# A change to a kernel

A Trainium2 kernel in Tile for eight cores. Each change is traced through the code before it is run; then its result is given, and at the end why.

## The inputs

From the reference program:

~~~python
D_MODEL = 1024
BATCH = 1
SEQ = 512
DEPTH = 1
ATT_PATTERNS = ((128, 1), (512, 4), (2048, 16))
ATT_GROUPS = len(ATT_PATTERNS)
ATT_HEADS = 8
ATT_HEAD_DIM = 64
ATT_WIDTH = ATT_HEADS * ATT_HEAD_DIM
ATT_BLOCK = 128
RWKV_WIDTH = D_MODEL
RWKV_HEAD_DIM = 64
RWKV_HEADS = RWKV_WIDTH // RWKV_HEAD_DIM
DECAY_LORA = 64
AAA_LORA = 64
GATE_LORA = 160
D_FF = 2816
CONV_WIDTH = 3
N_BRANCHES = 2
ATT_IN = ATT_GROUPS * 3 * ATT_WIDTH
RWKV_IN = 3 * RWKV_WIDTH + DECAY_LORA + AAA_LORA + GATE_LORA
GATE_IN = N_BRANCHES * D_MODEL
N_IN = ATT_IN + RWKV_IN + GATE_IN
RMS_EPS = 1e-6
GN_EPS = 64e-5
kernel_name = 'hybrid_dilated_attn_rwkv7_convffn_adaln'
_drawn_inputs = setup_float32
def setup_float32(seed: int = 0) -> dict:
    key = jax.random.key(0)
    ks = iter(jax.random.split(key, 32))
    f32 = jnp.float32
    L, D, C = DEPTH, D_MODEL, RWKV_WIDTH
    def nrm(shape, scale):
        return jax.random.normal(next(ks), shape, f32) * scale
    ramp = (jnp.arange(C, dtype=f32) / (C - 1)) ** 0.85
    inputs = {}
    inputs['x'] = nrm((BATCH, SEQ, D), 1.0)
    inputs['c'] = nrm((BATCH, D), 1.0)
    inputs['w_ada'] = nrm((L, D, 6 * D), 0.3 * D ** -0.5)
    inputs['b_ada'] = nrm((L, 6 * D), 0.02)
    inputs['norm1_w'] = 1.0 + nrm((L, D), 0.05)
    inputs['w_in'] = nrm((L, D, N_IN), D ** -0.5)
    inputs['b_gate'] = nrm((L, GATE_IN), 0.1)
    inputs['mu_shift'] = jax.random.uniform(next(ks), (L, RWKV_IN), f32)
    inputs['w0'] = -6.5 + 5.0 * ramp + nrm((L, C), 0.1)
    inputs['w2'] = nrm((L, DECAY_LORA, C), 0.1 * DECAY_LORA ** -0.5)
    inputs['a0'] = nrm((L, C), 0.1)
    inputs['a2'] = nrm((L, AAA_LORA, C), AAA_LORA ** -0.5)
    inputs['g2'] = nrm((L, GATE_LORA, C), GATE_LORA ** -0.5)
    inputs['k_k'] = 0.85 + nrm((L, C), 0.05)
    inputs['k_a'] = 1.0 + nrm((L, C), 0.05)
    inputs['r_k'] = nrm((L, RWKV_HEADS, RWKV_HEAD_DIM), 0.1)
    inputs['lnx_w'] = 1.0 + nrm((L, C), 0.05)
    inputs['lnx_b'] = nrm((L, C), 0.02)
    inputs['w_att_out'] = nrm((L, ATT_WIDTH, D), ATT_WIDTH ** -0.5)
    inputs['w_rwkv_out'] = nrm((L, C, D), C ** -0.5)
    inputs['w_o'] = nrm((L, D, D), D ** -0.5)
    inputs['norm2_w'] = 1.0 + nrm((L, D), 0.05)
    inputs['w_up'] = nrm((L, D, 2 * D_FF), D ** -0.5)
    inputs['conv_w'] = nrm((L, CONV_WIDTH, 2 * D_FF), CONV_WIDTH ** -0.5)
    inputs['conv_b'] = nrm((L, 2 * D_FF), 0.02)
    inputs['w_down'] = nrm((L, D_FF, D), D_FF ** -0.5)
    inputs['norm_f_w'] = 1.0 + nrm((D,), 0.05)
    return inputs
def setup_float32(seed=0):
    import zlib
    import numpy as np
    out = dict(_drawn_inputs(seed))
    spreads = {}
    factors = {'b_ada': 3.007,
     'norm1_w': 5.862,
     'b_gate': 8.0,
     'w2': 64.0,
     'a0': 8.0,
     'k_k': 200.0,
     'k_a': 7.638,
     'lnx_w': 200.0,
     'lnx_b': 200.0,
     'norm2_w': 29.544,
     'conv_b': 64.0,
     'w0': 6.216}
    for name, (base, spread) in spreads.items():
        noise = np.random.default_rng([zlib.crc32(name.encode()), seed]).standard_normal(out[name].shape)
        drawn = base * np.exp(spread * noise) if base else spread * noise
        out[name] = __import__('jax').numpy.asarray(drawn.astype(out[name].dtype))
    for name, factor in factors.items():
        out[name] = (out[name] * factor).astype(out[name].dtype)
    return out
def setup_inputs():
    return {k: jnp.asarray(v).astype(jnp.bfloat16) for k, v in setup_float32(0).items()}
~~~

## The kernel

This version passes the check below. Parts that the changes do not touch are left out, as marked.

~~~python
import concourse.bass as bass
from concourse import mybir
BF = mybir.dt.bfloat16
F32 = mybir.dt.float32
AF = mybir.ActivationFunctionType
ALU = mybir.AluOpType
AX = mybir.AxisListType
PSUM = bass.MemoryType.PSUM
GROUPS = [list(range(8))]
ALL = ("core_a", "core_b", "hbm")
ATT_IN = 4608
LOW = ATT_IN + 3072
GATE = LOW + 288
NEG = -1.0e9
def input_shard_spec():
    s = {n: (None, ALL) for n in ("w0", "a0", "k_k", "k_a", "lnx_w", "lnx_b", "b_gate")}
    s["r_k"] = (None, ALL, None)
    s["w2"] = (None, None, ALL)
    s["a2"] = (None, None, ALL)
    s["g2"] = (None, None, ALL)
    s["w_down"] = (None, ALL, None)
    return s
def kernel(tc, ins, outs):
    nc = tc.nc
    pid = nc.partition_id()
    out = outs[0]
    V, S, P, T = nc.vector, nc.scalar, nc.gpsimd, nc.tensor
    mm = T.matmul
    def bc(ap, axis, n):
        a = ap.unsqueeze(axis)
        shp = list(a.shape)
        shp[axis] = n
        return a.to_broadcast(shp)
    with tc.sbuf_pool(name="sb", bufs=1) as sb, tc.tile_pool(name="wk", bufs=2) as wk, \
            tc.tile_pool(name="psa", bufs=4, space=PSUM) as psa, \
            tc.tile_pool(name="psr", bufs=4, space=PSUM) as psr:
        def pA():
            return psa.tile([128, 512], F32, name="pa", tag="pa")
# ... lines 39 to 75 stand in the diff
            nc.sync.dma_start(out=t[:], in_=w_in[0, :, bass.ds(off, n)].rearrange("(k p) c -> p k c", p=128))
            return t
        wlo = wload("wlo", LOW, 288, 0)
        wk_ = wload("wkk", ATT_IN + 1024, 128, 128)
        wr_ = wload("wrr", ATT_IN, 128, 128)
        wv_ = wload("wvv", ATT_IN + 2048, 128, 128)
        wat = sb.tile([128, 8, 9, 64], BF, name="wat", tag="wat")
        for gs in (0, 1, 2, 3, 4, 5, 6, 7, 8):
            nc.sync.dma_start(out=wat[:, :, gs, :], in_=w_in[0, :, bass.ds(pid * 64 + gs * 512, 64)].rearrange("(k p) c -> p k c", p=128))
        wg_ = wload("wgt", GATE, 256, 256)
        wad2 = sb.tile([128, 8, 512], BF, name="wad2", tag="wad2")
# ... lines 87 to 110 stand in the diff
        P.memset(bones[64:128, 64:128], 1.0)
        ones = sb.tile([128, 128], BF, name="ones")
        P.memset(ones[:], 1.0)
        i64 = sb.tile([128, 64], BF, name="i64")
        V.tensor_tensor(i64[:], ident[:, 0:64], ident[:, 64:128], op=ALU.add)
        cmat = sb.tile([128, 128], BF, name="cmat")
        V.scalar_tensor_tensor(cmat[:], bones[:], -1.0 / 64, ident[:], ALU.mult, ALU.add)
        def sel(t, pat, base, cm, fill, op=ALU.is_ge):
            P.affine_select(out=t, in_=t, compare_op=op, fill=fill, base=base, pattern=pat, channel_multiplier=cm)
        mNU = sb.tile([128, 64], BF, name="mNU")
        mNL = sb.tile([128, 64], BF, name="mNL")
        mIU = sb.tile([128, 64], BF, name="mIU")
        P.memset(mNU[:], -1.0)
        P.memset(mNL[:], -1.0)
        P.memset(mIU[:], 1.0)
        for h in range(2):
            r = slice(64 * h, 64 * h + 64)
            sel(mNU[r], [[1, 64]], -1, -1, 0.0)
            sel(mNL[r], [[-1, 64]], -1, 1, 0.0)
            sel(mIU[r], [[1, 64]], 0, -1, 0.0)
        lvl = {}
        for b in (1, 2, 4, 8, 16, 32):
            n = 64 // b
            m2 = wk.tile([128, 128], BF, name="m2", tag="m2")
            P.memset(m2[:], 0.0)
            v = m2[:].rearrange("p (n r) -> p n r", r=2 * b)[:, :, 0:b]
            P.memset(v, 1.0)
# ... lines 138 to 140 left out
            P.tensor_tensor(m[:], m2[:, 0:64], m2[:, 64:128], op=ALU.add)
# ... lines 142 to 144 left out
        P.memset(m2[:], 0.0)
        v = m2[:].rearrange("p (n r) -> p n r", r=2)[:, :, 1:2]
        P.memset(v, 1.0)
        sel(v, [[-2, 64], [0, 1]], 0, 1, 0.0, ALU.is_equal)
        P.tensor_tensor(lv1t[:], m2[:, 0:64], m2[:, 64:128], op=ALU.add)
        mC = sb.tile([128, 128], BF, name="mC")
        mCt = sb.tile([128, 128], BF, name="mCt")
        mB = sb.tile([128, 128], BF, name="mB")
        mBt = sb.tile([128, 128], BF, name="mBt")
        for t in (mC, mCt):
            P.memset(t[:], 0.0)
        sel(mC[:], [[-1, 128]], 0, 1, NEG)
        sel(mCt[:], [[1, 128]], 0, -1, NEG)
        e4 = sb.tile([4, 128], BF, name="e4")
        P.memset(e4[:], 0.0)
        sel(e4[:].rearrange("p (n r) -> p n r", r=4), [[0, 32], [-1, 4]], 0, 1, 1.0, ALU.not_equal)
        pe4 = pA()
        mm(pe4[:, 0:128], e4[:], e4[:], start=True, stop=True)
        V.tensor_scalar(mB[:], pe4[:, 0:128], -NEG, NEG, op0=ALU.mult, op1=ALU.add)
        V.tensor_tensor(mBt[:], mB[:], mCt[:], op=ALU.min)
        V.tensor_tensor(mB[:], mB[:], mC[:], op=ALU.min)
# ... lines 166 to 185 stand in the diff
            return every
        ad1 = ada(wad1, 2, "ad1")
        ada1 = sb.tile([128, 16], F32, name="ada1")
# ... lines 189 to 195 stand in the diff
        for a in range(4):
            j = wk.tile([128, 1024], BF, name="junk", tag="junk")
            if a % 2 == 0:
# ... lines 199 to 240 stand in the diff
            V.scalar_tensor_tensor(z[0:M, 1:512], ps[0:M, 0:511], mu[0:M, i:i + 1], z[0:M, 1:512], ALU.mult, ALU.add)
            return z
        zwa = shifted(lambda k: wlo[:, k, 0:128], 128, 3, "zwa")
        zk = shifted(lambda k: wk_[:, k, :], 128, 1, "zk")
        zr = shifted(lambda k: wr_[:, k, :], 128, 0, "zr")
        zv = shifted(lambda k: wv_[:, k, :], 128, 2, "zv")
        S.activation(zwa[0:64, :], zwa[0:64, :], AF.Tanh)
        pw = pR()
        mm(pw[:], w2a2[0:64, :], zwa[0:64, :], start=True, stop=True)
        pa_ = pR()
        mm(pa_[:], w2a2[64:128, :], zwa[64:128, :], start=True, stop=True)
        thw = sb.tile([128, 512], F32, name="thw", tag="thw")
        S.activation(thw[:], pw[:], AF.Tanh, scale=0.5, bias=hw0[:, 0:1])
        tha = sb.tile([128, 512], BF, name="tha")
        S.activation(tha[:], pa_[:], AF.Tanh, scale=0.5, bias=hw0[:, 1:2])
        CD = -0.5 * 0.6065306597126334
# ... lines 257 to 274 stand in the diff
        emL = sb.tile([128, 512], BF, name="emL")
        S.activation(emL[:], L[:], AF.Exp, scale=-1.0)
        kmod = sb.tile([128, 512], BF, name="kmod")
# ... lines 278 to 291 stand in the diff
        V.tensor_tensor(rt[:], c8(zr), eL[:, :, 1:65], op=ALU.mult)
        HR = [slice(0, 64), slice(64, 128)]
        def pair(dst, lhs, rhs, cs=range(8), start=True, stop=True):
            for c in cs:
                for h in range(2):
                    r = HR[h]
                    mm(dst(r, c), lhs(r, c), rhs(r, c), start=start, stop=stop)
        def c3(ps):
            return ps[:].rearrange("p (a b) -> p a b", b=64)
        def g3(t):
            return lambda r, c: t[r, c, :]
        def masked(l, r, m, nm):
            ps = pR()
            p3 = c3(ps)
            pair(lambda q, c: p3[q, c, :], g3(l), g3(r))
            t = sb.tile([128, 8, 64], BF, name=nm)
            V.tensor_tensor(t[:], p3, bc(m[:], 1, 8), op=ALU.mult)
            return t
        N = masked(bt, at, mNU, "Nu")
        D = masked(at, bt, mNL, "Dl")
        aT = sb.tile([128, 8, 128], BF, name="aT")
# ... lines 313 to 315 left out
        zv3 = c8(zv)
        def transposed(srcs):
            ps = psr.tile([128, 2, 8, 64], BF, name="pr", tag="pr")
            for i, s in enumerate(srcs):
                for c in range(8):
                    for h in range(2):
                        r = HR[h]
                        T.transpose(ps[r, i, c, :], s[r, c, :], ident[r, r])
            return ps
        p1 = transposed((zv3, kt))
        S.activation(vT[:], p1[:, 0, :, :], AF.Copy)
        S.activation(kT[:], p1[:, 1, :, :], AF.Copy)
        AkT = masked(kt, at, mNU, "AkT")
        p2 = transposed((at, bt))
        S.activation(aT[:, :, 0:64], p2[:, 0, :, :], AF.Copy, scale=-1.0)
        S.activation(bT[:], p2[:, 1, :, :], AF.Copy)
        AbR = masked(bt, rt, mIU, "AbR")
        AkR = masked(kt, rt, mIU, "AkR")
        i64b = bc(i64[:], 1, 8)
        Tm = wk.tile([128, 8, 64], BF, name="Tm", tag="Tm")
        Qm = wk.tile([128, 8, 64], BF, name="Qm", tag="Qm")
        V.tensor_tensor(Tm[:], D[:], bc(lvl[1][:], 1, 8), op=ALU.mult)
        V.tensor_tensor(Tm[:], Tm[:], i64b, op=ALU.add)
        V.tensor_tensor(Qm[:], N[:], bc(lv1t[:], 1, 8), op=ALU.mult)
        V.tensor_tensor(Qm[:], Qm[:], i64b, op=ALU.add)
        for b in (2, 4, 8, 16, 32):
# ... lines 342 to 344 left out
            for hf in range(2):
                cs = range(4 * hf, 4 * hf + 4)
                cl = slice(4 * hf, 4 * hf + 4)
                px = pR()
                x3 = px[:, 0:256].rearrange("p (a b) -> p a b", b=64)
                pair(lambda r, c: x3[r, c - 4 * hf, :], g3(N), g3(Tm), cs)
                V.tensor_tensor(X[:, cl, :], x3, bc(lvl[b][:], 1, 4), op=ALU.mult)
                pq = pR()
                q3 = pq[:, 0:256].rearrange("p (a b) -> p a b", b=64)
                for c in cs:
                    for h in range(2):
                        r = HR[h]
                        mm(q3[r, c - 4 * hf, :], X[r, c, :], Qm[r, c, :], start=True, stop=False)
                        mm(q3[r, c - 4 * hf, :], ident[r, r], Qm[r, c, :], start=False, stop=True)
                S.activation(Qn[:, cl, :], q3, AF.Copy)
                if b < 32:
                    pt = pR()
                    t3 = pt[:, 0:256].rearrange("p (a b) -> p a b", b=64)
                    pair(lambda r, c: t3[r, c - 4 * hf, :], g3(Qm), g3(X), cs)
                    V.tensor_tensor(Tn[:, cl, :], t3, Tm[:, cl, :], op=ALU.add)
            Tm, Qm = Tn, Qn
        pz = pR()
        z3 = c3(pz)
        pair(lambda r, c: z3[r, c, :], g3(AkT), g3(vT))
        S.activation(aT[:, :, 64:128], z3, AF.Copy)
        UW = sb.tile([128, 8, 128], BF, name="UW", tag="UW")
        for hf in range(2):
            pu = pR()
            u3 = pu[:].rearrange("p (a b) -> p a b", b=128)
            cs = range(4 * hf, 4 * hf + 4)
            pair(lambda r, c: u3[r, c - 4 * hf, :], g3(Qm), g3(aT), cs)
            if hf == 0:
                S.activation(UW[:, 0:4, :], u3, AF.Copy)
# ... lines 378 to 381 left out
        pm = pR()
# ... lines 383 to 385 left out
        V.tensor_tensor(MT[:], m3, i64b, op=ALU.add)
        pg = pR()
        G3 = c3(pg)
        for c in range(7):
            for h in range(2):
                r = HR[h]
                mm(G3[r, c, :], bT[r, c, :], W(r, c), start=True, stop=False)
                mm(G3[r, c, :], kT[r, c, :], vT[r, c, :], start=False, stop=True)
        pr2 = pR()
# ... lines 395 to 397 left out
        V.tensor_tensor(RT[:], r3, rt[:], op=ALU.add)
        Sb = sb.tile([128, 8, 64], BF, name="Sb")
        GP = sb.tile([128, 7, 64], F32, name="GP")
        V.tensor_tensor(GP[:], G3[:, 0:7, :], eL[:, 0:7, 64:65].to_broadcast([128, 7, 64]), op=ALU.mult)
        V.tensor_copy(Sb[:, 1, :], GP[:, 0, :])
        pch = pR()
        C3 = c3(pch)
        for c in range(1, 7):
            for h in range(2):
                r = HR[h]
                mm(C3[r, c, :], MT[r, c, :], Sb[r, c, :], start=True, stop=True)
            V.scalar_tensor_tensor(Sb[:, c + 1, :], C3[:, c, :], eL[:, c, 64:65], GP[:, c, :], ALU.mult, ALU.add)
        py = pR()
        y3 = c3(py)
        for c in range(8):
            for h in range(2):
                r = HR[h]
                mm(y3[r, c, :], W(r, c), AbR[r, c, :], start=(c == 0), stop=False)
                mm(y3[r, c, :], vT[r, c, :], AkR[r, c, :], start=False, stop=False)
                if c > 0:
                    mm(y3[r, c, :], Sb[r, c, :], RT[r, c, :], start=False, stop=(c == 7))
        zg0 = shifted(lambda k: wlo[:, k, 128:256], 128, 4, "zg0")
        zg1 = shifted(lambda k: wlo[:, k, 256:288], 32, 5, "zg1")
        S.activation(zg0[:], zg0[:], AF.Tanh, scale=0.5)
        S.activation(zg1[0:32, :], zg1[0:32, :], AF.Tanh, scale=0.5)
        V.tensor_scalar(zg0[:], zg0[:], 0.5, 0.5, op0=ALU.mult, op1=ALU.add)
        V.tensor_scalar(zg1[0:32, :], zg1[0:32, :], 0.5, 0.5, op0=ALU.mult, op1=ALU.add)
        pgt = pA()
        mm(pgt[:], g2[:, 0, :], zg0[:], start=True, stop=False)
        mm(pgt[:], g2[0:32, 1, :], zg1[0:32, :], start=False, stop=True)
        gsb = sb.tile([128, 512], BF, name="gsb")
        S.activation(gsb[:], pgt[:], AF.Copy)
        rk = sb.tile([128, 512], BF, name="rk")
        V.scalar_tensor_tensor(rk[:], zr[:], pvf[:, 6:7], kmod[:], ALU.mult, ALU.mult)
        pb = pA()
        mm(pb[:], bones[:], rk[:], start=True, stop=True)
        bon = sb.tile([128, 512], BF, name="bon")
        V.tensor_tensor(bon[:], pb[:], zv[:], op=ALU.mult)
        V.tensor_scalar(bon[:], bon[:], pvf[:, 5:6], None, op0=ALU.add)
        V.tensor_tensor(bon[:], bon[:], gsb[:], op=ALU.mult)
        V.tensor_scalar(gsb[:], gsb[:], pvf[:, 4:5], None, op0=ALU.mult)
        ysb = sb.tile([128, 512], BF, name="ysb")
        S.activation(ysb[:], py[:], AF.Copy)
        pc = pR()
        mm(pc[:], cmat[:], ysb[:], start=True, stop=True)
        ysq = sb.tile([128, 512], BF, name="ysq")
        S.activation(ysq[:], pc[:], AF.Square)
        pvr = pR()
        mm(pvr[:], bones[:], ysq[:], start=True, stop=True)
        rst = sb.tile([128, 512], F32, name="rst", tag="rn")
        S.activation(rst[:], pvr[:], AF.Ln, scale=1.0 / 64, bias=gneps[:, 0:1])
        S.activation(rst[:], rst[:], AF.Exp, scale=-0.5)
        orw = sb.tile([128, 512], BF, name="orw")
# ... lines 451 to 481 stand in the diff
        for ti, tl in enumerate(tiles):
            ps = pA()
            for j, (g, i, kk) in enumerate(tl):
                o = ps[:, 128 * j:128 * j + 128]
                mm(o, gsl(qa[0:64, g, :], g, i), gsl(ka[0:64, g, :], g, kk), start=True, stop=False)
                mm(o, ident[:], (mCt if ti == 1 else mB if ti == 3 else mC)[:], start=False, stop=True)
            n = len(tl)
            V.tensor_reduce(mx[:, 4 * ti + 4 - n:4 * ti + 4], ps[:, 0:128 * n].rearrange("p (a b) -> p a b", b=128), axis=AX.X, op=ALU.max)
        V.tensor_tensor(mx[:, 1:4], mx[:, 1:4], mx[:, 5:8], op=ALU.max)
        prow = [pA() for _ in range(3)]
# ... lines 492 to 498 stand in the diff
        V.tensor_scalar(qa[64:65, :, :], bc(mrow[64:65, :], 1, 3), -1.0, None, op0=ALU.mult)
        po = pA()
        pT = []
        for ti, tl in enumerate(tiles):
            ps = pA()
            for j, (g, i, kk) in enumerate(tl):
                o = ps[:, 128 * j:128 * j + 128]
                mm(o, gsl(ka[:, g, :], g, kk), gsl(qa[:, g, :], g, i), start=True, stop=False)
                mm(o, ident[:], (mC if ti == 1 else mBt if ti == 3 else mCt)[:], start=False, stop=True)
            n = len(tl)
            p = sb.tile([128, 4, 128], BF, name=f"pT{ti}")
            S.activation(p[:, 0:n, :], ps[:, 0:128 * n].rearrange("p (a b) -> p a b", b=128), AF.Exp)
            for j, (g, i, kk) in enumerate(tl):
                mm(gsl(po[:], g, i), va[:, 4 * g + kk, :], p[:, j, :], start=(ti == 0 and j == 0), stop=(ti == 3 and j == 3))
        den = sb.tile([64, 512], F32, name="den", tag="mrow")
        S.activation(den[:], po[64:128, :], AF.Ln)
        S.activation(den[:], den[:], AF.Exp, scale=-1.0)
# ... lines 516 to 537 stand in the diff
            wo.append(sb.tile([128, 2, 1024], BF, name=f"wo{q}", tag=("wad1", "wgt", "wlo", "wo3")[q]))
            nc.sync.dma_start(out=wo[q][:], in_=ins["w_o"][0, 256 * q:256 * q + 256, :].rearrange("(k p) c -> p k c", p=128))
        wup = sb.tile([128, 8, 2, 352], BF, name="wup", tag="wat")
        for hf in range(2):
            nc.sync.dma_start(out=wup[:, :, hf, :], in_=ins["w_up"][0, :, bass.ds(pid * 352 + hf * 2816, 352)].rearrange("(k p) c -> p k c", p=128))
# ... lines 543 to 548 stand in the diff
            T.transpose(pt[:, k, :], xo[:, 128 * k:128 * k + 128], ident[0:64, 0:64])
        V.tensor_copy(xoT[:], pt[:])
        orr = sb.tile([128, 8, 64], BF, name="orr")
        a2a(orr[:], orw[:].rearrange("p (s f) -> p s f", s=8), "R p S f -> S p R f")
        gflat = gtr[:].rearrange("p r t f -> p (r t) f")
        pya = pA()
        ya3 = c3(pya)
        for d in range(8):
            for k in range(8):
                mm(ya3[:, d, :], wao[:, k, 128 * d:128 * d + 128], oar[:, k, :], start=(k == 0), stop=(k == 7))
        za = sb.tile([128, 8, 64], BF, name="za", tag="at")
        V.scalar_tensor_tensor(za[:], gflat[:, 0:8, :], 1.0, ya3, ALU.add, ALU.mult)
        pyr = pR()
        yr3 = c3(pyr)
        for d in range(8):
            for k in range(8):
                mm(yr3[:, d, :], wro[:, k, 128 * d:128 * d + 128], orr[:, k, :], start=(k == 0), stop=(k == 7))
        zz = sb.tile([128, 8, 64], BF, name="zz", tag="bt")
        V.scalar_tensor_tensor(zz[:], gflat[:, 8:16, :], 1.0, yr3, ALU.add, ALU.mult)
        V.tensor_tensor(zz[:], zz[:], za[:], op=ALU.add)
        pw2 = pR()
        w3 = c3(pw2)
        for d in range(8):
# ... lines 572 to 589 stand in the diff
        h2a = sb.tile([128, 8, 8, 64], BF, name="h2a", tag="xt")
        with tc.collective(replica_groups=GROUPS, shared_outs=[h2a[:]], sems=1) as cc:
            (rs,) = cc.sems
            inc = cc.remote_dma_broadcast_einops(h2a[:], h2[:], remote_sem=rs, repeat="R p k f -> S p R k f")
            cc.wait_inc(rs, inc, acquire=[h2a[:]])
        x2h = sb.tile([128, 8, 64], BF, name="x2h", tag="rt")
        x2l = sb.tile([128, 8, 64], BF, name="x2l", tag="kn")
        P.tensor_copy(x2h[:], x2[:])
        P.tensor_tensor(x2l[:], x2[:], x2h[:], op=ALU.subtract)
        pf = [pR(), pR()]
        for d in range(8):
# ... lines 601 to 608 stand in the diff
            M = MS[m]
            u = []
            for hf in range(2):
                ps = pA()
# ... lines 613 to 627 stand in the diff
            fs = fsb[:, hf]
            fr = frb[:, hf]
            for d4 in range(4):
                d = 4 * hf + d4
                ps = pA()
                for m in range(3):
                    mm(ps[:], wdn[0:MS[m], m, 128 * d:128 * d + 128], act[0:MS[m], m, :], start=(m == 0), stop=(m == 2))
                src = ps[:].rearrange("p (s f) -> p s f", s=8)
                if d % 2 == 0:
                    S.activation(fs[:, :, d4, :], src, AF.Identity, scale=gt2[:, d:d + 1])
                else:
                    V.tensor_scalar(fs[:, :, d4, :], src, gt2[:, d:d + 1], None, op0=ALU.mult)
            a2a(fr, fs, "R p S d f -> S p R d f")
            for d4 in range(4):
                o = pf[hf][0:64, 128 * d4:128 * d4 + 128]
                for r in range(8):
                    mm(o, fr[:, r, d4, :], ident[:], start=False, stop=(r == 7 and d4 == 3))
        sf = sb.tile([64, 4], F32, name="sf")
        for hf in range(2):
            j = wk.tile([64, 512], BF, name="junkf", tag="junkf")
            S.activation(j[:], pf[hf][0:64, :], AF.Square, accum_out=sf[:, hf:hf + 1])
        P.tensor_tensor(sf[:, 2:3], sf[:, 0:1], sf[:, 1:2], op=ALU.add)
        P.tensor_scalar(sf[:, 2:3], sf[:, 2:3], 1.0 / 1024, 1e-6, op0=ALU.mult, op1=ALU.add)
        P.tensor_tensor(sf[:, 3:4], sf[:, 2:3], mhalf[0:64, 0:1], op=ALU.pow)
# ... lines 652 to 660 stand in the diff
~~~

## The check

Each version is built for the chip and then run in the instruction-level simulator with its race detector on. The run must end, and the outputs must be finite and agree with the reference within bounds. A version can fail by a data race, a semaphore race, a deadlock, NaN or inf, wrong values, a read of memory that it has not written, or a refusal by the build. The simulator fills memory that was never written with NaN and refuses most reads of bytes that still belong to an earlier tile. Tile gives a tile its slot at its first write; tiles of one tag take their slots in the order in which the code first writes them, while other ready work may be reordered; a deadlock over slots is found when the kernel is built.

## Change 1, to the kernel above

~~~diff
--- before.py
+++ after.py
@@ -39,37 +39,33 @@
         def pR():
             return psr.tile([128, 512], F32, name="pr", tag="pr")
         w_in = ins["w_in"]
-        crow = sb.tile([128, 8], BF, name="crow")
-        nc.sync.dma_start(out=crow[:], in_=ins["c"][0].rearrange("(t p) -> p t", p=128))
+        rowA = sb.tile([72, 128], BF, name="rowA")
+        nc.sync.dma_start(out=rowA[0:8, :], in_=ins["c"][0].rearrange("(t p) -> t p", p=128))
         wad1 = sb.tile([128, 8, 256], BF, name="wad1", tag="wad1")
         nc.sync.dma_start(out=wad1[:], in_=ins["w_ada"][0, :, bass.ds(pid * 256, 256)].rearrange("(k p) c -> p k c", p=128))
+        nc.sync.dma_start(out=rowA[8:16, :], in_=ins["norm1_w"][0].rearrange("(t p) -> t p", p=128))
+        nc.sync.dma_start(out=rowA[16:24, :], in_=ins["norm2_w"][0].rearrange("(t p) -> t p", p=128))
+        nc.sync.dma_start(out=rowA[24:72, :], in_=ins["b_ada"][0].rearrange("(t p) -> t p", p=128))
         xt = sb.tile([128, 4, 1024], BF, name="xt", tag="xt")
         xr = ins["x"][0].rearrange("(a p) d -> a p d", p=128)
         for a in range(4):
             nc.scalar.dma_start(out=xt[:, a, :], in_=xr[a])
-        def vec(name, ap, shape):
-            t = sb.tile(shape, BF, name=name)
-            nc.gpsimd.dma_start(out=t[:], in_=ap)
-            return t
-        n1w = vec("n1w", ins["norm1_w"][0].rearrange("(t p) -> p t", p=128), [128, 8])
-        bada = vec("bada", ins["b_ada"][0].rearrange("(t p) -> p t", p=128), [128, 48])
+        rowB = sb.tile([15, 128], BF, name="rowB")
+        V.memset(rowB[:], 0.0)
         mu_s = ins["mu_shift"][0]
-        mu3 = vec("mu3", mu_s[0:3072].rearrange("(t q) -> q t", t=3)[bass.ds(pid * 128, 128), :], [128, 3])
-        mul = sb.tile([128, 3], BF, name="mul")
-        P.memset(mul[:], 0.0)
-        nc.gpsimd.dma_start(out=mul[:, 0:2], in_=mu_s[3072:3328].rearrange("(t p) -> p t", p=128))
-        nc.gpsimd.dma_start(out=mul[0:32, 2:3], in_=mu_s[3328:3360].rearrange("(t p) -> p t", p=32))
-        pv = sb.tile([128, 8], BF, name="pv")
+        nc.scalar.dma_start(out=rowB[9:12, :], in_=mu_s[0:3072].rearrange("(t q) -> t q", t=3)[:, bass.ds(pid * 128, 128)])
+        nc.scalar.dma_start(out=rowB[12:14, :], in_=mu_s[3072:3328].rearrange("(t p) -> t p", p=128))
+        nc.scalar.dma_start(out=rowB[14:15, 0:32], in_=mu_s[3328:3360].rearrange("(t p) -> t p", p=32))
         for i, n in enumerate(("w0", "a0", "k_k", "k_a", "lnx_w", "lnx_b")):
-            nc.gpsimd.dma_start(out=pv[:, i:i + 1], in_=ins[n][0].rearrange("(t p) -> p t", p=128))
-        nc.gpsimd.dma_start(out=pv[:, 6:7], in_=ins["r_k"][0].rearrange("h e -> (h e)").rearrange("(t p) -> p t", p=128))
-        bg = vec("bg", ins["b_gate"][0].rearrange("(t p) -> p t", p=128), [128, 2])
+            nc.scalar.dma_start(out=rowB[i:i + 1, :], in_=ins[n][0].rearrange("(t p) -> t p", p=128))
+        nc.scalar.dma_start(out=rowB[6:7, :], in_=ins["r_k"][0].rearrange("h e -> (h e)").rearrange("(t p) -> t p", p=128))
+        nc.scalar.dma_start(out=rowB[7:9, :], in_=ins["b_gate"][0].rearrange("(t p) -> t p", p=128))
         w2a2 = sb.tile([128, 128], BF, name="w2a2")
-        nc.gpsimd.dma_start(out=w2a2[0:64, :], in_=ins["w2"][0])
-        nc.gpsimd.dma_start(out=w2a2[64:128, :], in_=ins["a2"][0])
+        nc.scalar.dma_start(out=w2a2[0:64, :], in_=ins["w2"][0])
+        nc.scalar.dma_start(out=w2a2[64:128, :], in_=ins["a2"][0])
         g2 = sb.tile([128, 2, 128], BF, name="g2")
-        nc.gpsimd.dma_start(out=g2[:, 0, :], in_=ins["g2"][0, 0:128, :])
-        nc.gpsimd.dma_start(out=g2[0:32, 1, :], in_=ins["g2"][0, 128:160, :])
+        nc.scalar.dma_start(out=g2[:, 0, :], in_=ins["g2"][0, 0:128, :])
+        nc.scalar.dma_start(out=g2[0:32, 1, :], in_=ins["g2"][0, 128:160, :])
         def wload(name, col, n, dyn):
             t = sb.tile([128, 8, n], BF, name=name, tag=name)
             off = (pid * dyn + col) if dyn else col
@@ -87,24 +83,23 @@
         nc.sync.dma_start(out=wad2[:], in_=ins["w_ada"][0, :, bass.ds(pid * 512 + 2048, 512)].rearrange("(k p) c -> p k c", p=128))
         xo = sb.tile([64, 1024], BF, name="xo")
         nc.sync.dma_start(out=xo[:], in_=ins["x"][0, bass.ds(pid * 64, 64), :])
-        n2w = vec("n2w", ins["norm2_w"][0].rearrange("(t p) -> p t", p=128), [128, 8])
         wao = sb.tile([64, 8, 1024], BF, name="wao", tag="wao")
         nc.sync.dma_start(out=wao[:], in_=ins["w_att_out"][0].rearrange("(k p) c -> p k c", p=64))
         wro = sb.tile([128, 8, 1024], BF, name="wro")
         for q in range(4):
             nc.sync.dma_start(out=wro[:, 2 * q:2 * q + 2, :], in_=ins["w_rwkv_out"][0, 256 * q:256 * q + 256, :].rearrange("(k p) c -> p k c", p=128))
-        cvb = sb.tile([128, 2, 3, 4], BF, name="cvb")
-        P.memset(cvb[:], 0.0)
-        for hf in range(2):
-            for j in range(4):
-                src = ins["conv_w"][0, j] if j < 3 else ins["conv_b"][0]
-                nc.gpsimd.dma_start(out=cvb[:, hf, 0:2, j], in_=src[bass.ds(pid * 352 + hf * 2816, 256)].rearrange("(t p) -> p t", p=128))
-                nc.gpsimd.dma_start(out=cvb[0:96, hf, 2:3, j], in_=src[bass.ds(pid * 352 + hf * 2816 + 256, 96)].rearrange("(t p) -> p t", p=96))
-        nfb = sb.tile([64, 1024], BF, name="nfb")
-        nc.gpsimd.dma_start(out=nfb[:], in_=ins["norm_f_w"][:].partition_broadcast(64))
         ident = sb.tile([128, 128], BF, name="ident")
         P.memset(ident[:], 0.0)
         P.affine_select(out=ident[:], in_=ident[:], compare_op=ALU.not_equal, fill=1.0, base=0, pattern=[[-1, 128]], channel_multiplier=1)
+        mhalf = sb.tile([128, 4], F32, name="mhalf")
+        P.memset(mhalf[:], -0.5)
+        gneps = sb.tile([128, 3], F32, name="gneps")
+        P.memset(gneps[:, 0:1], 64e-5)
+        P.memset(gneps[:, 1:2], 1e-6)
+        P.memset(gneps[:, 2:3], 1e-30)
+        pw_ = psa.tile([128, 512], F32, name="pa", tag="pa")
+        for i in range(50):
+            mm(pw_[:, 0:128], ident[:], ident[:], start=True, stop=True)
         bones = sb.tile([128, 128], BF, name="bones")
         P.memset(bones[:], 0.0)
         P.memset(bones[0:64, 0:64], 1.0)
@@ -166,20 +161,24 @@
         scm = sb.tile([128, 8, 64], BF, name="scm")
         P.memset(scm[:], 1.0)
         P.memset(scm[:, :, 0:1], 0.0)
-        mhalf = sb.tile([128, 4], F32, name="mhalf")
-        P.memset(mhalf[:], -0.5)
-        gneps = sb.tile([128, 2], F32, name="gneps")
-        P.memset(gneps[:, 0:1], 64e-5)
-        P.memset(gneps[:, 1:2], 1e-6)
-        def ada(wt, n, nm):
-            ps = pA()
+        ptA = psr.tile([128, 72], BF, name="pr", tag="pr")
+        T.transpose(ptA[:], rowA[:], ident[0:72, 0:72])
+        colA = sb.tile([128, 72], F32, name="colA")
+        V.tensor_copy(colA[:], ptA[:])
+        crow = sb.tile([128, 8], BF, name="crow")
+        V.tensor_copy(crow[:], ptA[:, 0:8])
+        n1w = colA[:, 8:16]
+        n2w = colA[:, 16:24]
+        bada = colA[:, 24:72]
+        def ada(wt, n, nm, stream=None):
+            ps = pR()
             for t in range(n):
                 for k in range(8):
                     mm(ps[:, t:t + 1], wt[:, k, 128 * t:128 * t + 128], crow[:, k:k + 1], start=(k == 0), stop=(k == 7))
             mine = sb.tile([128, n], F32, name=nm + "m")
             V.tensor_copy(mine[:], ps[:, 0:n])
             every = sb.tile([128, 8, n], F32, name=nm + "e")
-            with tc.collective(replica_groups=GROUPS, shared_outs=[every[:]], sems=1) as cc:
+            with tc.collective(replica_groups=GROUPS, shared_outs=[every[:]], sems=1, stream=stream) as cc:
                 (rs,) = cc.sems
                 inc = cc.remote_dma_broadcast_einops(every[:], mine[:], remote_sem=rs, repeat="R p f -> S p R f")
                 cc.wait_inc(rs, inc, acquire=[every[:]])
@@ -189,7 +188,7 @@
         V.tensor_tensor(ada1[:], ad1[:].rearrange("p r f -> p (r f)"), bada[:, 0:16], op=ALU.add)
         sh1 = ada1[:, 0:8]
         s1 = sb.tile([128, 8], F32, name="s1")
-        V.scalar_tensor_tensor(s1[:], ada1[:, 8:16], 1.0, n1w[:], ALU.add, ALU.mult)
+        V.scalar_tensor_tensor(s1[:], ada1[:, 8:16], 1.0, n1w, ALU.add, ALU.mult)
         ss = sb.tile([128, 4], F32, name="ss")
         rs1 = sb.tile([128, 4], F32, name="rs1")
         xn = sb.tile([128, 4, 1024], BF, name="xn", tag="xn")
@@ -199,42 +198,42 @@
                 S.activation(j[:], xt[:, a, :], AF.Square, accum_out=ss[:, a:a + 1])
             else:
                 V.scalar_tensor_tensor(j[:], xt[:, a, :], 1.0, xt[:, a, :], ALU.mult, ALU.mult, accum_out=ss[:, a:a + 1])
-        for a2 in range(2):
-            c2 = slice(2 * a2, 2 * a2 + 2)
-            P.tensor_scalar(ss[:, c2], ss[:, c2], 1.0 / 1024, 1e-6, op0=ALU.mult, op1=ALU.add)
-            P.tensor_tensor(rs1[:, c2], ss[:, c2], mhalf[:, 0:2], op=ALU.pow)
+        for a in range(4):
+            c1 = slice(a, a + 1)
+            P.tensor_scalar(ss[:, c1], ss[:, c1], 1.0 / 1024, 1e-6, op0=ALU.mult, op1=ALU.add)
+            P.tensor_tensor(rs1[:, c1], ss[:, c1], mhalf[:, 0:1], op=ALU.pow)
+        hT = sb.tile([128, 8, 512], BF, name="hT", tag="hT")
+        pts = [psa.tile([128, 2, 512], BF, name="pa", tag="pa") for _ in range(4)]
         for a in range(4):
             V.tensor_scalar(xn[:, a, :], xt[:, a, :], rs1[:, a:a + 1], None, op0=ALU.mult)
-        hT = sb.tile([128, 8, 512], BF, name="hT", tag="hT")
-        for k2 in range(4):
-            pt = psa.tile([128, 2, 512], BF, name="pa", tag="pa")
-            for k in range(2):
-                for a in range(4):
-                    T.transpose(pt[:, k, 128 * a:128 * a + 128], xn[:, a, 256 * k2 + 128 * k:256 * k2 + 128 * k + 128], ident[:])
-            for k in range(2):
-                kk = 2 * k2 + k
-                if k == 0:
-                    S.activation(hT[:, kk, :], pt[:, k, :], AF.Identity, scale=s1[:, kk:kk + 1], bias=sh1[:, kk:kk + 1])
-                else:
-                    V.tensor_scalar(hT[:, kk, :], pt[:, k, :], s1[:, kk:kk + 1], sh1[:, kk:kk + 1], op0=ALU.mult, op1=ALU.add)
-        mu = sb.tile([128, 6], F32, name="mu")
+            for kk in range(8):
+                T.transpose(pts[kk // 2][:, kk % 2, 128 * a:128 * a + 128], xn[:, a, 128 * kk:128 * kk + 128], ident[:])
+        for kk in range(8):
+            src = pts[kk // 2][:, kk % 2, :]
+            if kk in (1, 3, 6):
+                S.activation(hT[:, kk, :], src, AF.Identity, scale=s1[:, kk:kk + 1], bias=sh1[:, kk:kk + 1])
+            else:
+                V.tensor_scalar(hT[:, kk, :], src, s1[:, kk:kk + 1], sh1[:, kk:kk + 1], op0=ALU.mult, op1=ALU.add)
+        ptB = psr.tile([128, 16], BF, name="pr", tag="pr")
+        T.transpose(ptB[:, 0:15], rowB[:], ident[0:15, 0:15])
+        colB = sb.tile([128, 16], F32, name="colB")
+        V.tensor_copy(colB[:, 0:15], ptB[:, 0:15])
+        mu = colB[:, 9:15]
         omu = sb.tile([128, 6], F32, name="omu")
-        V.tensor_copy(mu[:, 0:3], mu3[:])
-        V.tensor_copy(mu[:, 3:6], mul[:])
-        V.tensor_scalar(omu[:], mu[:], -1.0, 1.0, op0=ALU.mult, op1=ALU.add)
-        pvf = sb.tile([128, 8], F32, name="pvf")
-        V.tensor_copy(pvf[:, 0:7], pv[:, 0:7])
-        hw0 = sb.tile([128, 4], F32, name="hw0")
+        V.tensor_scalar(omu[:], mu, -1.0, 1.0, op0=ALU.mult, op1=ALU.add)
+        pvf = colB
+        hw0 = sb.tile([128, 5], F32, name="hw0")
         V.tensor_scalar(hw0[:, 0:2], pvf[:, 0:2], 0.5, None, op0=ALU.mult)
         V.tensor_scalar(hw0[:, 2:3], pvf[:, 3:4], 0.5, None, op0=ALU.mult)
         V.tensor_scalar(hw0[:, 3:4], pvf[:, 3:4], -0.5, 1.0, op0=ALU.mult, op1=ALU.add)
+        V.tensor_scalar(hw0[:, 4:5], pvf[:, 2:3], 0.5, None, op0=ALU.mult)
         hbg = sb.tile([128, 2], F32, name="hbg")
-        V.tensor_scalar(hbg[:], bg[:], 0.5, None, op0=ALU.mult)
+        V.tensor_scalar(hbg[:], colB[:, 7:9], 0.5, None, op0=ALU.mult)
         def proj(ps, w, M):
             for k in range(8):
                 mm(ps[0:M, :], w(k), hT[:, k, :], start=(k == 0), stop=(k == 7))
         def shifted(w, M, i, nm):
-            ps = pA()
+            ps = (pA if i > 3 else pR)()
             proj(ps, w, M)
             z = sb.tile([128, 512], BF, name=nm)
             S.activation(z[0:M, :], ps[0:M, :], AF.Identity, scale=omu[0:M, i:i + 1])
@@ -257,18 +256,15 @@
         V.tensor_scalar(thw[:], thw[:], CD, CD, op0=ALU.mult, op1=ALU.add)
         L = sb.tile([128, 512], F32, name="L", tag="L")
         V.tensor_tensor_scan(L[:], scm[:].rearrange("p a b -> p (a b)"), thw[:], 0.0, ALU.mult, ALU.add)
-        kkr = sb.tile([128, 512], BF, name="kkr")
-        V.tensor_scalar(kkr[:], zk[:], pvf[:, 2:3], None, op0=ALU.mult)
         sq = sb.tile([128, 512], BF, name="sq")
-        V.tensor_tensor(sq[:], kkr[:], kkr[:], op=ALU.mult)
+        S.activation(sq[:], zk[:], AF.Square, scale=pvf[:, 2:3])
         pn = pR()
         mm(pn[:], bones[:], sq[:], start=True, stop=True)
         rn = sb.tile([128, 512], F32, name="rn", tag="rn")
-        V.tensor_scalar(rn[:], pn[:], 1e-24, None, op0=ALU.max)
-        S.activation(rn[:], rn[:], AF.Ln)
+        S.activation(rn[:], pn[:], AF.Ln, bias=gneps[:, 2:3])
         S.activation(rn[:], rn[:], AF.Exp, scale=-0.5)
         kn = sb.tile([128, 512], BF, name="kn", tag="kn")
-        V.tensor_tensor(kn[:], kkr[:], rn[:], op=ALU.mult)
+        V.scalar_tensor_tensor(kn[:], rn[:], 1.0e12, zk[:], ALU.min, ALU.mult)
         eL = sb.tile([128, 8, 65], F32, name="eL")
         P.memset(eL[:, :, 0:1], 1.0)
         S.activation(eL[:, :, 1:65], L[:].rearrange("p (a b) -> p a b", a=8), AF.Exp)
@@ -278,14 +274,34 @@
         V.tensor_scalar(kmod[:], tha[:], hw0[:, 2:3], hw0[:, 3:4], op0=ALU.mult, op1=ALU.add)
         V.tensor_tensor(kmod[:], kmod[:], zk[:], op=ALU.mult)
         asg = sb.tile([128, 512], BF, name="asg")
-        V.tensor_scalar(asg[:], tha[:], 0.5, 0.5, op0=ALU.mult, op1=ALU.add)
+        V.tensor_scalar(asg[:], tha[:], hw0[:, 4:5], hw0[:, 4:5], op0=ALU.mult, op1=ALU.add)
+        qa = sb.tile([65, 3, 512], BF, name="qa")
+        ka = sb.tile([65, 3, 512], BF, name="ka")
+        P.memset(ka[64:65, :, :], 1.0)
+        for g in range(3):
+            ps = pA()
+            proj(ps, lambda k: wat[:, k, 3 * g:3 * g + 2, :], 128)
+            S.activation(qa[0:64, g, :], ps[0:64, :], AF.Copy, scale=0.125)
+            V.tensor_copy(ka[0:64, g, :], ps[64:128, :])
+        va = sb.tile([128, 12, 128], BF, name="va", tag="va")
+        P.memset(va[:, :, 64:128], 1.0)
+        def gsl(ap2, g, i):
+            if g == 0:
+                return ap2[:, 128 * i:128 * i + 128]
+            return ap2.rearrange("p (a r) -> p r a", r=4)[:, i, :]
+        for q in range(3):
+            ps = pA()
+            for i in range(4):
+                for k in range(8):
+                    mm(ps[:, 64 * i:64 * i + 64], gsl(hT[:, k, :], q, i), wat[:, k, 3 * q + 2, :], start=(k == 0), stop=(k == 7))
+            V.tensor_copy(va[:, 4 * q:4 * q + 4, 0:64], ps[:, 0:256].rearrange("p (a b) -> p a b", b=64))
         def c8(t):
             return t[:].rearrange("p (a b) -> p a b", a=8)
         at = sb.tile([128, 8, 64], BF, name="at", tag="at")
         bt = sb.tile([128, 8, 64], BF, name="bt", tag="bt")
         kt = sb.tile([128, 8, 64], BF, name="kt", tag="kt")
         rt = sb.tile([128, 8, 64], BF, name="rt", tag="rt")
-        V.tensor_tensor(at[:], c8(kn), eL[:, :, 0:64], op=ALU.mult)
+        V.scalar_tensor_tensor(at[:], c8(kn), pvf[:, 2:3], eL[:, :, 0:64], ALU.mult, ALU.mult)
         V.tensor_tensor(asg[:], asg[:], kn[:], op=ALU.mult)
         V.tensor_tensor(bt[:], c8(asg), c8(emL), op=ALU.mult)
         V.tensor_tensor(kt[:], c8(kmod), c8(emL), op=ALU.mult)
@@ -451,31 +467,11 @@
         V.tensor_tensor(orw[:], pc[:], rst[:], op=ALU.mult)
         V.tensor_tensor(orw[:], orw[:], gsb[:], op=ALU.mult)
         V.tensor_tensor(orw[:], orw[:], bon[:], op=ALU.add)
-        def a2a(dst, src, pat):
-            with tc.collective(replica_groups=GROUPS, shared_outs=[dst], sems=1) as cc:
+        def a2a(dst, src, pat, stream=None):
+            with tc.collective(replica_groups=GROUPS, shared_outs=[dst], sems=1, stream=stream) as cc:
                 (rs,) = cc.sems
                 inc = cc.remote_dma_broadcast_einops(dst, src, remote_sem=rs, rearrange=pat)
                 cc.wait_inc(rs, inc, acquire=[dst])
-        qa = sb.tile([65, 3, 512], BF, name="qa")
-        ka = sb.tile([65, 3, 512], BF, name="ka")
-        P.memset(ka[64:65, :, :], 1.0)
-        for g in range(3):
-            ps = pA()
-            proj(ps, lambda k: wat[:, k, 3 * g:3 * g + 2, :], 128)
-            S.activation(qa[0:64, g, :], ps[0:64, :], AF.Copy, scale=0.125)
-            V.tensor_copy(ka[0:64, g, :], ps[64:128, :])
-        va = sb.tile([128, 12, 128], BF, name="va", tag="va")
-        P.memset(va[:, :, 64:128], 1.0)
-        def gsl(ap2, g, i):
-            if g == 0:
-                return ap2[:, 128 * i:128 * i + 128]
-            return ap2.rearrange("p (a r) -> p r a", r=4)[:, i, :]
-        for q in range(3):
-            ps = pA()
-            for i in range(4):
-                for k in range(8):
-                    mm(ps[:, 64 * i:64 * i + 64], gsl(hT[:, k, :], q, i), wat[:, k, 3 * q + 2, :], start=(k == 0), stop=(k == 7))
-            V.tensor_copy(va[:, 4 * q:4 * q + 4, 0:64], ps[:, 0:256].rearrange("p (a b) -> p a b", b=64))
         tiles = [[(0, i, i) for i in range(4)], [(0, i, i - 1) for i in range(1, 4)],
                  [(1, i, i) for i in range(4)], [(2, i, i) for i in range(4)]]
         mx = sb.tile([128, 16], BF, name="mx")
@@ -492,7 +488,7 @@
         for g, c0 in ((0, 0), (1, 8), (2, 12)):
             for i in range(4):
                 mm(gsl(prow[g][0:1, :], g, i), mx[:, c0 + i:c0 + i + 1], ident[:], start=True, stop=True)
-        mrow = sb.tile([65, 512], F32, name="mrow", tag="mrow")
+        mrow = sb.tile([65, 512], BF, name="mrow")
         V.tensor_copy(mrow[64:65, :], prow[0][0:1, :])
         V.tensor_tensor(mrow[64:65, :], prow[1][0:1, :], mrow[64:65, :], op=ALU.max)
         V.tensor_tensor(mrow[64:65, :], prow[2][0:1, :], mrow[64:65, :], op=ALU.max)
@@ -516,22 +512,22 @@
         oat = sb.tile([64, 512], BF, name="oat")
         V.tensor_tensor(oat[:], po[0:64, :], den[:], op=ALU.mult)
         oar = sb.tile([64, 8, 64], BF, name="oar")
-        a2a(oar[:], oat[:].rearrange("p (s f) -> p s f", s=8), "R p S f -> S p R f")
+        a2a(oar[:], oat[:].rearrange("p (s f) -> p s f", s=8), "R p S f -> S p R f", "side")
         gts = sb.tile([128, 8, 2, 64], BF, name="gts")
         gtr = sb.tile([128, 8, 2, 64], BF, name="gtr")
         for t in range(2):
             ps = pA()
             proj(ps, lambda k: wg_[:, k, 128 * t:128 * t + 128], 128)
             S.activation(gts[:, :, t, :], ps[:].rearrange("p (s f) -> p s f", s=8), AF.Tanh, scale=0.5, bias=hbg[:, t:t + 1])
-        a2a(gtr[:], gts[:], "R p S t f -> S p R t f")
-        ad2 = ada(wad2, 4, "ad2")
+        a2a(gtr[:], gts[:], "R p S t f -> S p R t f", "side")
+        ad2 = ada(wad2, 4, "ad2", "side")
         ada2 = sb.tile([128, 32], F32, name="ada2")
         V.tensor_tensor(ada2[:], ad2[:].rearrange("p r f -> p (r f)"), bada[:, 16:48], op=ALU.add)
         gt1h = sb.tile([128, 8], F32, name="gt1h")
         V.tensor_scalar(gt1h[:], ada2[:, 0:8], 0.5, None, op0=ALU.mult)
         sh2 = ada2[:, 8:16]
         s2 = sb.tile([128, 8], F32, name="s2")
-        V.scalar_tensor_tensor(s2[:], ada2[:, 16:24], 1.0, n2w[:], ALU.add, ALU.mult)
+        V.scalar_tensor_tensor(s2[:], ada2[:, 16:24], 1.0, n2w, ALU.add, ALU.mult)
         gt2 = ada2[:, 24:32]
         wo = []
         for q in range(4):
@@ -543,6 +539,18 @@
         wdn = sb.tile([128, 3, 1024], BF, name="wdn", tag="xn")
         nc.sync.dma_start(out=wdn[:, 0:2, :], in_=ins["w_down"][0, 0:256, :].rearrange("(k p) c -> p k c", p=128))
         nc.sync.dma_start(out=wdn[0:96, 2, :], in_=ins["w_down"][0, 256:352, :])
+        rowC = sb.tile([24, 128], BF, name="rowC")
+        V.memset(rowC[:], 0.0)
+        for hf in range(2):
+            o = pid * 352 + hf * 2816
+            b = 12 * hf
+            for j in range(3):
+                nc.sync.dma_start(out=rowC[b + 2 * j:b + 2 * j + 2, :], in_=ins["conv_w"][0, j][bass.ds(o, 256)].rearrange("(t p) -> t p", p=128))
+            nc.sync.dma_start(out=rowC[b + 6:b + 8, :], in_=ins["conv_b"][0][bass.ds(o, 256)].rearrange("(t p) -> t p", p=128))
+            nc.sync.dma_start(out=rowC[b + 8:b + 11, 0:96], in_=ins["conv_w"][0][:, bass.ds(o + 256, 96)])
+            nc.sync.dma_start(out=rowC[b + 11:b + 12, 0:96], in_=ins["conv_b"][0][bass.ds(o + 256, 96)].rearrange("(t p) -> t p", p=96))
+        nfb = sb.tile([64, 1024], BF, name="nfb")
+        nc.sync.dma_start(out=nfb[:], in_=ins["norm_f_w"][:].partition_broadcast(64))
         xoT = sb.tile([128, 8, 64], F32, name="xoT")
         pt = psa.tile([128, 8, 64], BF, name="pa", tag="pa")
         for k in range(8):
@@ -572,18 +580,18 @@
             for k in range(8):
                 mm(w3[:, d, :], wo[k // 2][:, k % 2, 128 * d:128 * d + 128], zz[:, k, :], start=(k == 0), stop=(k == 7))
         x2 = sb.tile([128, 8, 64], F32, name="x2", tag="thw")
-        V.tensor_tensor(x2[:], w3, bc(gt1h[:], 2, 64), op=ALU.mult)
-        V.tensor_tensor(x2[:], x2[:], xoT[:], op=ALU.add)
         x2s = sb.tile([128, 8, 64], BF, name="x2s", tag="kt")
-        S.activation(x2s[:], x2[:], AF.Square)
+        xs = sb.tile([128, 8, 64], F32, name="xs", tag="L")
+        for d in range(8):
+            V.scalar_tensor_tensor(x2[:, d, :], w3[:, d, :], gt1h[:, d:d + 1], xoT[:, d, :], ALU.mult, ALU.add)
+            S.activation(x2s[:, d, :], x2[:, d, :], AF.Square)
+            P.tensor_scalar(xs[:, d, :], x2[:, d, :], s2[:, d:d + 1], None, op0=ALU.mult)
         pn2 = pR()
         for k in range(8):
             mm(pn2[:, 0:64], ones[:], x2s[:, k, :], start=(k == 0), stop=(k == 7))
         r2 = sb.tile([128, 64], F32, name="r2")
         S.activation(r2[:], pn2[:, 0:64], AF.Ln, scale=1.0 / 1024, bias=gneps[:, 1:2])
         S.activation(r2[:], r2[:], AF.Exp, scale=-0.5)
-        xs = sb.tile([128, 8, 64], F32, name="xs", tag="L")
-        V.tensor_tensor(xs[:], x2[:], bc(s2[:], 2, 64), op=ALU.mult)
         V.tensor_tensor(xs[:], xs[:], bc(r2[:], 1, 8), op=ALU.mult)
         h2 = sb.tile([128, 8, 64], BF, name="h2")
         V.tensor_tensor(h2[:], xs[:], bc(sh2, 2, 64), op=ALU.add)
@@ -601,8 +609,12 @@
             o = pf[d // 4][0:64, 128 * (d % 4):128 * (d % 4) + 128]
             mm(o, x2h[:, d, :], ident[:], start=(d % 4 == 0), stop=False)
             mm(o, x2l[:, d, :], ident[:], start=False, stop=False)
-        cv = sb.tile([128, 2, 3, 4], F32, name="cv")
-        V.tensor_copy(cv[:], cvb[:])
+        ptC = psr.tile([128, 24], BF, name="pr", tag="pr")
+        T.transpose(ptC[:], rowC[:], ident[0:24, 0:24])
+        cv = sb.tile([128, 24], F32, name="cv")
+        V.tensor_copy(cv[:], ptC[:])
+        def cvp(hf, m, j):
+            return 12 * hf + (8 + j if m == 2 else 6 + m if j == 3 else 2 * j + m)
         MS = [128, 128, 96]
         act = sb.tile([128, 3, 512], BF, name="act", tag="va")
         for m in range(3):
@@ -613,15 +625,16 @@
                 for k in range(8):
                     mm(ps[0:M, :].rearrange("p (r f) -> p r f", r=8), wup[:, k, hf, 128 * m:128 * m + M], h2a[:, :, k, :], start=(k == 0), stop=(k == 7))
                 cf = wk.tile([128, 512], F32, name=f"cf{hf}", tag=f"cf{hf}")
-                w_ = lambda j: cv[0:M, hf, m, j:j + 1]
+                w_ = lambda j: cv[0:M, cvp(hf, m, j):cvp(hf, m, j) + 1]
                 S.activation(cf[0:M, :], ps[0:M, :], AF.Identity, scale=w_(2), bias=w_(3))
                 V.scalar_tensor_tensor(cf[0:M, 1:512], ps[0:M, 0:511], w_(1), cf[0:M, 1:512], ALU.mult, ALU.add)
                 V.scalar_tensor_tensor(cf[0:M, 2:512], ps[0:M, 0:510], w_(0), cf[0:M, 2:512], ALU.mult, ALU.add)
                 u.append(cf)
             th = wk.tile([128, 512], F32, name="th", tag="th")
             S.activation(th[0:M, :], u[0][0:M, :], AF.Tanh, scale=0.5)
-            V.scalar_tensor_tensor(th[0:M, :], th[0:M, :], 1.0, u[0][0:M, :], ALU.add, ALU.mult)
-            V.scalar_tensor_tensor(act[0:M, m, :], th[0:M, :], 0.5, u[1][0:M, :], ALU.mult, ALU.mult)
+            P.tensor_scalar(th[0:M, :], th[0:M, :], 0.5, 0.5, op0=ALU.mult, op1=ALU.add)
+            P.tensor_tensor(th[0:M, :], th[0:M, :], u[0][0:M, :], op=ALU.mult)
+            V.tensor_tensor(act[0:M, m, :], th[0:M, :], u[1][0:M, :], op=ALU.mult)
         fsb = sb.tile([128, 2, 8, 4, 64], BF, name="fsb", tag="wad2")
         frb = sb.tile([128, 2, 8, 4, 64], BF, name="frb", tag="hT")
         for hf in range(2):
@@ -652,9 +665,11 @@
         fo = sb.tile([64, 1024], BF, name="fo", tag="UW")
         for hf in range(2):
             V.scalar_tensor_tensor(fo[:, 512 * hf:512 * hf + 512], pf[hf][0:64, :], sf[:, 3:4], nfb[:, 512 * hf:512 * hf + 512], ALU.mult, ALU.mult)
-        fa = sb.tile([64, 8, 1024], BF, name="fa", tag="wao")
-        with tc.collective(replica_groups=GROUPS, shared_outs=[fa[:]], sems=1) as cc:
-            (rs,) = cc.sems
-            inc = cc.remote_dma_broadcast_einops(fa[:], fo[:], remote_sem=rs, repeat="R p f -> S p R f")
-            cc.wait_inc(rs, inc, acquire=[fa[:]])
-        nc.sync.dma_start(out=out[0].rearrange("(r p) d -> p r d", p=64), in_=fa[:])
+        fa = sb.tile([64, 2, 8, 512], BF, name="fa", tag="wao")
+        with tc.collective(replica_groups=GROUPS, shared_outs=[fa[:]], sems=2) as cc:
+            for hf in range(2):
+                inc = cc.remote_dma_broadcast_einops(fa[:, hf], fo[:, 512 * hf:512 * hf + 512], remote_sem=cc.sems[hf], repeat="R p f -> S p R f")
+            for hf in range(2):
+                cc.wait_inc(cc.sems[hf], inc, acquire=[fa[:, hf]])
+        for hf in range(2):
+            nc.sync.dma_start(out=out[0].rearrange("(r p) d -> p r d", p=64)[:, :, 512 * hf:512 * hf + 512], in_=fa[:, hf])
~~~

### Trace

1. Hunks in diff order.
 - Loads: `rowA` [72,128] and `rowB` [15,128] take vectors as rows. `n1w`, `bada`, `mu3`, `mul`, `pv`, `bg` go; GpSimd loads move to the scalar queue.
 - `n2w`, `cvb`, `nfb` loads leave. `mhalf` and a 3-column `gneps` come earlier. `pw_` (tag "pa") takes 50 matmuls.
 - `ptA` (tag "pr") gives `colA`, `crow`; `ada` uses `pR` and takes `stream`.
 - `s1` reads `n1w` as a view. `rs1` goes per column; four `pts` banks; `ptB` gives `colB`; `hw0` gains column 4; `shifted` picks its pool.
 - `kkr` is removed and `k_k` moves into `sq`, `asg`, `at`. The q/k/v projection moves up.
 - `mrow` becomes BF. Three collectives get "side".
 - `rowC`, `nfb` on sync; `x2`, `x2s`, `xs` per `d`; `ptC`/`cv`/`cvp`; SiLU on GpSimd; `fa` split in two with two semaphores.

2. `rowA`: is each row written before `T.transpose(ptA[:], rowA[:], ident[0:72, 0:72])`? The rows are 0:8 (1024/128), 8:16, 16:24 and 24:72 (6144/128 = 48). All 72 are covered. Row t, column p holds element 128t+p, so `colA[p, t]` equals the old "p t" layout. Views 8:16, 16:24 and 24:72 match n1w, n2w and bada. `crow` copies 0:8 as BF. `ident` is made before the transpose in the text. The output is BF like the input, 72 elements, an even run.

3. `rowB`: memset on all 15 rows, then DMAs. Rows 0..5 are w0, a0, k_k, k_a, lnx_w, lnx_b; 6 r_k; 7:9 b_gate (2048/8 = 256 elements); 9:12 the three mu blocks at pid*128; 12:14 two blocks of 128; 14 has 32 elements with zeros after. Tile orders the memset before the overlapping DMAs. After transpose, `mu = colB[:, 9:15]` gives index 0..2 for r, k, v, 3 and 4 for the low blocks, 5 for the 32-row block, matching `shifted(..., 3, "zwa")` through `5, "zg1"`. `pvf = colB` keeps indices 0..6.

4. The transpose into `ptB[:, 0:15]` has an odd count of 2-byte outputs. Does that damage anything? The Trainium skill's PSUM page says such transposes write pairs as 4-byte words and pair a last lone slot with zero. The pairs are (0,1)…(12,13), then (14, zero). The zero falls in column 15, inside the 16-wide tile, and `ptB[:, 0:15]` never reads it. `colB` column 15 is neither written nor read. Closed by the width of 16.

5. The "pa" slots, four banks: first writes are `pw_`, `pe4`, `pts0..3`, three q/k tiles, three v tiles, then `zg0`, `zg1`, `pgt`, `pb` and attention. `pw_` has no reader and is done after its last matmul; `pe4` is done after the `mB` op. Could `pts` starve? All four are first written at a=0 (kk = 0, 2, 4, 6), and need only `pw_` and `pe4` gone, which wait on nothing later. At a=3 they are complete, and eight ops free them. Each is 2*512*2 = 2048 bytes, one bank. The transposes do not accumulate, so clearing bits is harmless. ScalarE and VectorE read the same bank for kk = 0 and 1, an any-engine bank collision that Tile's same-bank tracking serializes.

6. The "pr" slots: `ptA`, ada1's `ps`, `ptB`, zwa, zk, zr, zv, `pw`, `pa_`, `pn`, and so on. Each of those named has local readers (`colA`, `mine`, `colB`, z) not dependent on later "pr" tiles. Late in the kernel: ad2's `ps`, `pyr`, `pw2`, `pn2`, `pf0`, `pf1`, `ptC`. The held tiles at the end are `pf0` and `pf1`, leaving two slots for `ptC`. In `ada`, `start=(k == 0)` on column t clears bits of earlier finished columns only; no data is lost. No slot cycle.

7. Row statistics: for a = 0, `ss[:, 0:1]` is scaled and raised with `mhalf[:, 0:1]`; a = 3 the same. Shapes are [128,1] throughout. `hT` uses kk in (1,3,6) on ScalarE and the rest on VectorE; all eight kk are written.

8. The k_k algebra: `sq` = (k_k*zk)², which equals kkr². Old `kn` = k_k*zk*rn; new `kn` = min(rn,1e12)*zk. `at` multiplies by `pvf[:, 2:3]`, which restores k_k. `asg` = 0.5*k_k*tha + 0.5*k_k = k_k*sigmoid, then times `kn`, which restores `bt`. Is a zero norm finite? ln(1e-30) ≈ -69.1, exp(34.5) ≈ 1e15, clipped to 1e12, the old ceiling 1/sqrt(1e-24). With k_k near 170, rn is small and `kn` keeps BF relative precision. `hw0[:, 4:5]` is built from column 2, correctly; both pointer scalars are F32. Printed later lines use `kn` only through `at` and `asg`.

9. The moved projection reads `hT`, `wat` and `proj`, all defined above it. `qa[64:65]` is written later from `mrow`, before the three-group matmuls read `qa[:, g, :]`. `ka[64:65]` has its memset. `va` gets both halves. `c8` is not needed there. `wup` (tag "wat") and `act` (tag "va") still come after the last readers.

10. `mrow` in BF: does it round the maxima? `mx` is BF, and a matmul with `ident` copies each value exactly into F32, so BF holds it exactly and `max` preserves it. `den` keeps tag "mrow"; whether or not the untagged `mrow` shares that slot, `den` reads `po`, which follows `qa`, which follows `mrow`'s last read. No inversion.

11. "side" streams: `oar`, `gtr` and ad2's `every` are separate destinations, each in its own `tc.collective` with its own `cc.sems` and `wait_inc(..., acquire=...)`. All cores run the same order. Could a main-stream collective meet their increments? Each wait names the semaphore its own `with` yielded. The implementation of `stream` is not printed; nothing in the printed lines names another collective's semaphore.

12. `rowC`: b = 0 or 12. Rows b..b+5 are conv_w j with two chunks, b+6:b+8 conv_b, b+8:b+11 the [3,96] tails, b+11 the bias tail. `cvp(0,0,0)`=0, `cvp(0,1,2)`=5, `cvp(1,0,3)`=18, `cvp(1,2,3)`=23. Each matches its row. All 24 rows are filled; tail columns 96..127 are zero, and `w_` leaves them out of its `cv` operands because M = 96.

13. `x2`: for d = 0..7, VectorE reads `w3` in PSUM with scalar `gt1h[:, d:d+1]` and SBUF `xoT`, one PSUM input. GpSimd reads SBUF `x2` and `s2`, legal, no PSUM. `xs` takes tag "L" earlier than before, but `L`'s printed readers ended at eL/emL, long before `w3`. `x2s` in "kt" likewise follows the old `kt` readers.

14. SiLU: (0.5*tanh+0.5)*u0*u1 equals the old product. GpSimd works on SBUF F32 with partitions 0:M. `th` and `cf` rotate in two slots, each with its last reader in the same trip.

15. `fa` is 2*8*512 elements, the same bytes as before in "wao". hf = 0 and 1 write disjoint halves on distinct semaphores. `inc` from hf = 1 serves both; the two broadcasts have equal shapes, so the amounts agree. Each `acquire` half precedes its output DMA, whose [64,8,512] slice matches `fa[:, hf]`.

16. Remaining operands: the moved HWDGE loads do not cast (BF inputs, BF tiles), as the DMA page requires. `nfb` repeats only its source, which is allowed. Space: kkr's 1024 bytes per partition go, and the new rows and columns are a few hundred bytes each, so growth is small.

17. No fault follows. The riskiest new accesses are the 15-wide transpose, closed by `ptB`'s 16 columns, and the "side" collectives, closed by each `wait_inc` on its own `rs`. The unprinted behaviour of `stream` is the residual risk. The forecast is a pass.

Verdict before the run: it passes the check (chance of passing: 85 in 100).

### Result

The version passed the check.

## Why change 1 passed

A near version read memory that it had not written, or went out of bounds:

~~~text
concourse.bass_interp.WorkerFailure: Worker process crashed during simulation: 1 (exit code 1), 2 (exit code 1), 3 (exit code 1), 4 (exit code 1), 5 (exit code 1), 6 (exit code 1), 7 (exit code 1), 8 (exit code 1)
Worker 1 raised ValueError: rowC_1674: access pattern [[256, 3], [1, 256]] at element offset 0, with 2-byte elements, spans bytes [0, 512) of each partition, counted from the tensor's first byte there, but the tensor's bytes there are [0, 256). On trn2 a run past the end does not wrap into the next partition: it lands on whatever is allocated after the tensor in the same one. Keep the access inside the tensor, or allocate one tensor that covers the whole range
[cut]
~~~

From that version to this one:

~~~diff
--- before.py
+++ after.py
@@ -545,5 +545,6 @@
             o = pid * 352 + hf * 2816
             b = 12 * hf
-            nc.sync.dma_start(out=rowC[b:b + 6, :].rearrange("(j t) p -> j t p", t=2), in_=ins["conv_w"][0][:, bass.ds(o, 256)].rearrange("j (t p) -> j t p", p=128))
+            for j in range(3):
+                nc.sync.dma_start(out=rowC[b + 2 * j:b + 2 * j + 2, :], in_=ins["conv_w"][0, j][bass.ds(o, 256)].rearrange("(t p) -> t p", p=128))
             nc.sync.dma_start(out=rowC[b + 6:b + 8, :], in_=ins["conv_b"][0][bass.ds(o, 256)].rearrange("(t p) -> t p", p=128))
             nc.sync.dma_start(out=rowC[b + 8:b + 11, 0:96], in_=ins["conv_w"][0][:, bass.ds(o + 256, 96)])
~~~

The place where the change could most easily break is the fill of `rowC`, where partition rows replace the old column loads. Six conv_w rows per half form a (j, t) grid, and the tempting form is one DMA over that grid.

The near version did that with `rowC[b:b + 6, :].rearrange("(j t) p -> j t p", t=2)`. The message shows the resulting pattern `[[256, 3], [1, 256]]`: three steps of 256 elements (two 128-element rows), each followed by a run of 256 elements. That run spans 512 bytes, while the tile has 256 per partition. The message says that a run past the end does not wrap into the next partition; the Trainium skill's SBUF and DMA pages give the rule behind it: the partition comes from dim 0 alone, and a later dim runs on inside the same partition.

This version loops `for j in range(3)` and writes `rowC[b + 2 * j:b + 2 * j + 2, :]`. Dim 0 then steps one row for two partitions, and each run is 128 elements, or 256 bytes. The grouped (t p) view stays on the DRAM source.

The rows still agree with the reader. `cvp` gives `2 * j + m` for m below 2 and j below 3, 6 or 7 for the bias, and 8 to 11 for the tails, plus 12 for the second half.

The trace in hindsight. The forecast was right. Step 12 covers the fill of `rowC`: it counted the 24 rows and matched them to `cvp`. It did not test the destination's access pattern, so the risk that broke the near version closed without its rule, and step 17 ranked the 15-wide transpose and the "side" collectives above it.

Step 1 is false in "GpSimd loads move to the scalar queue": norm1_w, norm2_w, b_ada, the conv loads and norm_f_w go to `nc.sync`; the `rowB` loads, w2, a2 and g2 go to `nc.scalar`.

Step 11's `stream` argument rested on unprinted behaviour. The pass settles it for the simulator. No chip run is shown.

To carry over. When a change turns column loads into row loads of an SBUF tile, check that each DMA's SBUF side walks partitions in dim 0 only and that its later dims stay inside one partition's row; put grouped views on the DRAM side or split the DMA.
